# A change to a kernel

A Trainium2 kernel in raw Bass. Each change is traced through the code before it is run; then its result is given, and at the end why.

## The inputs

From the reference program:

~~~python
D_MODEL = 1024
BATCH = 1
SEQ = 512
DEPTH = 1
HEAD_DIM = 64
NSA_HEADS = 8
NSA_KV_HEADS = 2
NSA_GROUP = NSA_HEADS // NSA_KV_HEADS
CMP_LEN = 32
CMP_STRIDE = 16
CMP_HID = 128
SLC_LEN = 64
SLC_TOPN = 16
WINDOW = 512
DSA_HEADS = 8
DSA_KV_RANK = 128
IDX_HEADS = 8
IDX_DIM = 64
DSA_TOPK_MAX = 256
N_EXPERTS = 32
MOE_TOPK = 4
D_EXPERT = 1024
SWIGLU_LIMIT = 7.0
SWIGLU_ALPHA = 1.702
REL_BUCKETS = 32
REL_MAX_DIST = 128
N_BIAS_HEADS = NSA_HEADS + DSA_HEADS
Q_BLOCK = 128
MOE_ROW_BLOCK = 128
NORM_EPS = 1e-6
NEG = -1e30
kernel_name = 'hybrid_nsa_dsa_moe_block'
_drawn_inputs = setup_inputs
def setup_inputs(seed: int = 0) -> dict:
    key = jax.random.key(seed)
    ks = jax.random.split(key, 32)
    L, D, dk = DEPTH, D_MODEL, HEAD_DIM
    d_in = sum(_in_widths())
    f32 = jnp.float32
    def nrm(k, shape, scale):
        return jax.random.normal(k, shape, f32) * scale
    def gain(k, n):
        return 1.0 + 0.02 * jax.random.normal(k, (L, n), f32)
    return {
        'x': jax.random.normal(ks[0], (BATCH, SEQ, D), f32),
        'attn_norm': gain(ks[1], D),
        'w_in': nrm(ks[2], (L, D, d_in), D ** -0.5),
        'nsa_q_norm': gain(ks[3], dk),
        'nsa_k_norm': gain(ks[4], dk),
        'cmp_k_pe': nrm(ks[5], (L, CMP_LEN, dk), 0.1),
        'cmp_k_w1': nrm(ks[6], (L, CMP_LEN * dk, CMP_HID), (CMP_LEN * dk) ** -0.5),
        'cmp_k_b1': nrm(ks[7], (L, CMP_HID), 0.01),
        'cmp_k_w2': nrm(ks[8], (L, CMP_HID, dk), CMP_HID ** -0.5),
        'cmp_v_pe': nrm(ks[9], (L, CMP_LEN, dk), 0.1),
        'cmp_v_w1': nrm(ks[10], (L, CMP_LEN * dk, CMP_HID), (CMP_LEN * dk) ** -0.5),
        'cmp_v_b1': nrm(ks[11], (L, CMP_HID), 0.01),
        'cmp_v_w2': nrm(ks[12], (L, CMP_HID, dk), CMP_HID ** -0.5),
        'dsa_kv_norm': gain(ks[13], DSA_KV_RANK),
        'dsa_w_uk': nrm(ks[14], (L, DSA_KV_RANK, dk), DSA_KV_RANK ** -0.5),
        'dsa_w_uv': nrm(ks[15], (L, DSA_KV_RANK, dk), DSA_KV_RANK ** -0.5),
        'dsa_q_norm': gain(ks[16], dk),
        'dsa_k_norm': gain(ks[17], dk),
        'w_branch_a': nrm(ks[18], (L, NSA_HEADS * dk, D), (NSA_HEADS * dk) ** -0.5),
        'w_branch_b': nrm(ks[19], (L, DSA_HEADS * dk, D), (DSA_HEADS * dk) ** -0.5),
        'w_out': nrm(ks[20], (L, D, D), D ** -0.5),
        'rel_bias': nrm(ks[21], (REL_BUCKETS, N_BIAS_HEADS), 0.2),
        'ffn_norm': gain(ks[22], D),
        'w_router': nrm(ks[23], (L, D, N_EXPERTS), D ** -0.5),
        'b_router': nrm(ks[24], (L, N_EXPERTS), 0.01),
        'w_gate_up': nrm(ks[25], (L, N_EXPERTS, D, 2 * D_EXPERT), D ** -0.5),
        'b_gate_up': nrm(ks[26], (L, N_EXPERTS, 2 * D_EXPERT), 0.01),
        'w_down': nrm(ks[27], (L, N_EXPERTS, D_EXPERT, D), D_EXPERT ** -0.5),
        'b_down': nrm(ks[28], (L, N_EXPERTS, D), 0.01),
    }
def setup_inputs(seed=0):
    import zlib
    import numpy as np
    out = dict(_drawn_inputs(seed))
    spreads = {}
    factors = {'nsa_q_norm': 4.773,
     'nsa_k_norm': 4.259,
     'cmp_k_pe': 3.171,
     'cmp_k_b1': 8.0,
     'cmp_v_b1': 24.83,
     'dsa_kv_norm': 3.247,
     'dsa_q_norm': 3.641,
     'dsa_k_norm': 6.757,
     'b_gate_up': 8.0,
     'b_down': 21.638,
     'cmp_v_pe': 2.919,
     'b_router': 2.78}
    for name, (base, spread) in spreads.items():
        noise = np.random.default_rng([zlib.crc32(name.encode()), seed]).standard_normal(out[name].shape)
        drawn = base * np.exp(spread * noise) if base else spread * noise
        out[name] = __import__('jax').numpy.asarray(drawn.astype(out[name].dtype))
    for name, factor in factors.items():
        out[name] = (out[name] * factor).astype(out[name].dtype)
    return out
~~~

## The kernel

This version passes the check below. Parts that the changes do not touch are left out, as marked.

~~~python
import math
import numpy as np
import concourse.bass as bass
from concourse import mybir
F32 = mybir.dt.float32
F32R = mybir.dt.float32r
I32 = mybir.dt.int32
U32 = mybir.dt.uint32
ALU = mybir.AluOpType
ACT = mybir.ActivationFunctionType
AX = mybir.AxisListType
P = 128
S = 512
NT = S // P
D = 1024
DC = D // P
HD = 64
NH = 8
N_CMP = (S - 32) // 16 + 1
# ... lines 20 to 23 left out
EPS = 1e-6
NE = 32
# ... lines 26 to 33 stand in the diff
    rel = (S - 1) - m
    n = np.maximum(rel, 0)
# ... lines 36 to 42 left out
def pre_moe(nc, io, sb, sem, bank, mem):
    ident, flip = mem["ident"], mem["flip"]
# ... lines 45 to 47 left out
    stat = sb("stat", [P, 4, 32], 17.75)
# ... lines 49 to 102 left out
    oT_lo = sb("oT_lo", [P, 8, S], 188, F32R)
    sig = sb("sig", [P, 2, NT, 512], 108)
    merged = sb("merged", [P, NT, D], 124)
    mT_hi = sb("mT_hi", [P, DC, S], 140, F32R)
    mT_lo = sb("mT_lo", [P, DC, S], 156, F32R)
    x2 = mem["x2"]
    x_loaded = [sem(f"x_loaded{t}") for t in range(NT)]
    gain_loaded, tab_loaded, small_loaded = sem("gain_loaded"), sem("tab_loaded"), sem("small_loaded")
    w_loaded = [sem(f"w_loaded{i}") for i in range(3)]
    consts_made = mem["consts_made"]
    tab_masked, vec_stored = sem("tab_masked"), sem("vec_stored")
# ... lines 114 to 119 stand in the diff
    aux_made, aux_out = sem("aux_made"), sem("aux_out")
# ... lines 121 to 130 left out
    x_reloaded, x2_made = sem("x_reloaded"), mem["x2_made"]
# ... lines 132 to 232 left out
    def pool(pl):
# ... lines 234 to 237 left out
        pl.affine_select(out=ident[:], in_=ident[:], compare_op=ALU.is_equal, fill=0.0, base=0,
                         pattern=[[-1, P]], channel_multiplier=1).then_inc(consts_made, 1)
        pl.affine_select(out=flip[:], in_=flip[:], compare_op=ALU.is_equal, fill=0.0, base=1 - P,
                         pattern=[[1, P]], channel_multiplier=1).then_inc(consts_made, 1)
        pl.affine_select(out=row_ok[:], in_=row_ok[:], compare_op=ALU.is_ge, fill=0.0, base=-31,
                         pattern=[[0, 1]], channel_multiplier=1).then_inc(consts_made, 1)
# ... lines 244 to 249 left out
            src = bass.AP(io["vec_dram"].tensor, 4 * q * 5 * P, [[1, P], [5 * P, 4], [1, S]])
# ... lines 251 to 254 left out
        for qi in range(1, NT):
            pl.wait_ge(idx_added, qi * NH)
            part = score[qi][:, qi * P:(qi + 1) * P]
            pl.affine_select(out=part, in_=part, compare_op=ALU.is_ge, fill=MASKED, base=0,
                             pattern=[[-1, P]], channel_multiplier=1).then_inc(causal_cut, 1)
# ... lines 260 to 281 left out
        def transpose(out, a):
            n = a.shape[0]
            return te.matmul(out, a, ident[0:n, 0:n], is_transpose=True, start=True, stop=True)
# ... lines 285 to 511 left out
    def scalar(ac):
        smalls = [
# ... lines 514 to 518 left out
            (pe[:], io["pe_cols"]), (b1[:], io["b1_cols"]),
            (k_gain[:, 4, :], io["dsa_k_norm"][0].partition_broadcast(P)),
        ] + [(k_gain[:, j, :], io["nsa_k_norm"][0].partition_broadcast(P)) for j in range(4)]
        assert len(smalls) == SMALL_LOADS
        ac.dma_start(tab[0:N_BUCKETS, :], io["rel_bias"]).then_inc(tab_loaded, 16)
        ac.dma_start(hot[:], io["bias_hot"]).then_inc(tab_loaded, 16)
        for dst, src in smalls:
            ac.dma_start(dst, src).then_inc(small_loaded, 16)
        def aux_copy(name, dst, src, func=ACT.Copy, inc=True, **kw):
            ac.wait_ge(aux_made, AUX.index(name) + 1)
            i = ac.activation(dst, src, func, **kw)
# ... lines 530 to 536 stand in the diff
            ac.wait_ge(w_loaded[u % 3], unit_loaded(u))
            if u >= 2:
                ac.wait_ge(proj_step, unit_used(u - 2))
            ac.activation(w_hi[u % 2][:, :, 0:n], w_raw[u % 3][:, :, 0:n], ACT.Copy).then_inc(w_hi_made, 1)
        for t in range(NT):
            ac.wait_ge(x_loaded[t], 16)
# ... lines 543 to 549 stand in the diff
        for j in range(8):
            t, half = j // 2, j % 2
            ac.wait_ge(hT_made, j + 1)
            ac.activation(hT_hi[:, 4 * half:4 * half + 4, t * P:(t + 1) * P],
                          bank[:, j % 4, :].rearrange("p (c q) -> p c q", c=4), ACT.Copy).then_inc(hT_hi_out, 1)
        split_unit(1)
        def wait_bank(g, t):
            ac.wait_ge(proj_step, bank_made(g, t))
        def square_rows(rows):
            ac.activation(junk[:, 0:rows.shape[1] * rows.shape[2]].rearrange("p (a b) -> p a b", a=rows.shape[1]),
                          rows, ACT.Square).then_inc(squared, 1)
        for g in range(NG):
            if g + 1 < NG:
                split_unit(2 * g + 2)
            for t in range(NT):
                wait_bank(g, t)
                b = bank[:, t, :]
                if g == G_CKV:
                    if t == 0:
                        ac.wait_ge(hT_lo_out, 8)
                    ac.activation(ckv_rows[:, t, :], b[:, 0:P], ACT.Copy).then_inc(act_step, 1)
                    ac.activation(iw[:, t, :], b[:, P:P + NH], ACT.Copy, scale=NH ** -0.5).then_inc(proj_out, 1)
                elif g == G_IQ:
                    ac.activation(iqT[:, t, :], b, ACT.Copy).then_inc(proj_out, 1)
                elif g in (G_BQ, G_AQ):
                    rows = bq_rows if g == G_BQ else aq_rows
                    ac.activation(rows[:, t * NH:(t + 1) * NH, :], b.rearrange("p (h d) -> p h d", h=NH), ACT.Copy).then_inc(proj_out, 1)
# ... lines 577 to 603 left out
            elif g == G_AQ:
# ... lines 605 to 608 left out
                root(3, NT * NH)
                ac.wait_ge(aux_made, AUX.index("bqT3") + 1)
                for n in range(N_RELU):
                    w = (n // NH + 2) * P
                    ac.wait_ge(idx_made, n + 1)
                    if n >= 2:
# ... lines 615 to 621 stand in the diff
                    aux_copy(f"aqT{c}", aqT[:, c, :], aux(f"aqT{c}"))
        ac.wait_ge(act_step, 4 + 4 + 8)
        ac.wait_ge(proj_out, 24)
        ac.activation(k_square[:], k_rows[:].rearrange("p t j d -> p (t j) d"), ACT.Square).then_inc(squared, 1)
        root(4, NT * 5)
        for kv in range(2):
            ac.wait_ge(aux_made, AUX.index("hid") + 1)
            i = ac.activation(hidT[:, kv].rearrange("p g j -> p (g j)"), aux("hid")[:, 62 * kv:62 * kv + 62],
                              ACT.Gelu_apprx_tanh, bias=b1[:, kv:kv + 1])
# ... lines 631 to 637 stand in the diff
        v = aux("kcvc")[0:N_CMP, 0:2 * P].rearrange("p (a d) -> p a d", a=4)
# ... lines 639 to 641 left out
        ac.activation(junk[0:N_CMP, 0:P].rearrange("p (a b) -> p a b", a=2), kc_rows[:], ACT.Square).then_inc(squared, 1)
        root(5, 2, N_CMP)
# ... lines 644 to 646 left out
        def move_pT(n):
# ... lines 648 to 657 left out
            ac.activation(dst, src, ACT.Copy).then_inc(pT_out, 1)
# ... lines 659 to 678 left out
        for m_, (kind, ab, c, us) in enumerate(MERGE):
# ... lines 680 to 693 left out
            if m_ == 7:
                for j in range(8):
                    t, half = j // 2, j % 2
                    ac.wait_ge(mT_made, j + 1)
                    ac.activation(mT_hi[:, 4 * half:4 * half + 4, t * P:(t + 1) * P],
                                  bank[:, j, :].rearrange("p (c q) -> p c q", c=4), ACT.Copy).then_inc(mT_hi_out, 1)
# ... lines 700 to 706 left out
    def vector(ve):
        count = [0]
        def step(instruction):
            count[0] += 1
            instruction.then_inc(dve_step, 1)
            ve.wait_ge(dve_step, count[0])
# ... lines 713 to 719 stand in the diff
            sq = junk[:, 0:a * b].rearrange("p (a b) -> p a b", a=a) if sq is None else sq
            ve.wait_ge(squared, NT - 1 + n + 1)
            step(ve.reduce_sum(stat[0:parts, 0, 0:a], sq, axis=AX.X))
            mean(n, a, b, parts)
            inverse(n, a, parts)
            step(ve.tensor_tensor(rows, rows, stat[0:parts, 3, 0:a].unsqueeze(2).to_broadcast([parts, a, b]), ALU.mult))
            ve.tensor_tensor(rows, rows, gain, ALU.mult).then_inc(normed, 1)
        def split_unit(u):
            n = unit_width(u)
# ... lines 729 to 740 stand in the diff
        ve.tensor_scalar(aq_gain[:], aq_gain[:], HD ** -0.5, None, ALU.mult).then_inc(gains_scaled, 1)
        split_unit(0)
        for j in range(8):
# ... lines 744 to 746 left out
            ve.tensor_tensor(hT_lo[v], bank[:, j % 4, :].rearrange("p (c q) -> p c q", c=4), hT_hi[v].bitcast(F32),
                             ALU.subtract).then_inc(hT_lo_out, 1)
# ... lines 749 to 800 left out
        def make_logit(n):
# ... lines 802 to 814 left out
            else:
                add = logit[n % 5][:, 0:w] if n in masks else bias_of(it)
# ... lines 817 to 819 left out
        def scale_p(n):
# ... lines 821 to 834 left out
            else:
                v = logit[n % 5][:, 0:keys(it)]
                g = 3 * it["head"] + {"sel": 1, "win": 2}.get(it["kind"], 0)
                gate = gates[:, it["qi"], g:g + 1]
# ... lines 839 to 845 left out
        for n in range(N_ITEMS + 5):
# ... lines 847 to 854 left out
            if n >= 4:
                for g, gr in enumerate(groups):
                    if gr["last"] == n - 4:
                        ve.wait_ge(o_hi_out, g + 1)
                        dst, src = o_view(oT_lo, g)
                        ve.tensor_tensor(dst, src, o_view(oT_hi, g)[0].bitcast(F32), ALU.subtract).then_inc(o_lo_out, 1)
            if n == EARLY_SPLIT:
                split_unit(P1_UNITS)
        for m_, (kind, ab, c, us) in enumerate(MERGE):
# ... lines 864 to 869 left out
            for t in range(NT):
                src = bank[:, 4 * (m_ % 2) + t, :]
                if kind == BRANCH:
                    ve.wait_ge(gate_out, 4 * (2 * c + ab) + t + 1)
                    ve.wait_ge(proj_step, bank_made(NG + m_, t))
                    if ab == 0:
                        ve.tensor_tensor(merged[:, t, cols], src, sig[:, 0, t, :], ALU.mult).then_inc(branch_out, 1)
                    else:
                        step(ve.tensor_tensor(sig[:, 1, t, :], src, sig[:, 1, t, :], ALU.mult))
                        ve.tensor_tensor(merged[:, t, cols], merged[:, t, cols], sig[:, 1, t, :], ALU.add).then_inc(branch_out, 1)
                elif kind == OUT:
# ... lines 881 to 886 stand in the diff
                    ve.wait_ge(mT_hi_out, j + 1)
                    v = (slice(None), slice(4 * half, 4 * half + 4), slice(t * P, (t + 1) * P))
                    ve.tensor_tensor(mT_lo[v], bank[:, j, :].rearrange("p (c q) -> p c q", c=4), mT_hi[v].bitcast(F32),
# ... lines 890 to 897 stand in the diff
def moe(nc, io, out, sb, sem, bank, mem):
    ident, x2 = mem["ident"], mem["x2"]
# ... lines 900 to 915 stand in the diff
    fstat = sb("fstat", [P, 4, NT], 133.25)
    onehot = sb("onehot", [P, NT, TOPK, NE], 200)
    picked = sb("picked", [P, NT, TOPK, NE], 202)
    logits = sb("logits", [P, NT, NE], 204)
    chosen = sb("chosen", [P, NT, NE], 204.5)
    place = sb("place", [P, NT, NE], 205)
    top_val = sb("top_val", [P, NT, 8], 205.5)
    top_idx = sb("top_idx", [P, NT, 8], 205.75, U32)
# ... lines 924 to 939 stand in the diff
    lo = [sb(f"lo{i}", [P, 2048], 100 + 8 * i, F32R) for i in range(SPLIT)]
    xg = [sb(f"xg{i}", [P, D], 132 + 4 * i) for i in range(2)]
# ... lines 942 to 945 left out
    sg = sb("sg", [P, D], 164)
    lin = sb("lin", [P, D], 168)
    ybuf = [sb(f"ybuf{i}", [P, D], 4 + 4 * i) for i in range(2)]
    glu = sb("glu", [P, D], 12)
    act_rows = sb("act_rows", [P, D], 200)
    pick = [sb(f"pick{i}", [2 * NE, P], 204 + 0.5 * i, F32R) for i in range(2)]
    tok_col = [sb(f"tok_col{i}", [P, 1], 205 + i / 32, I32) for i in range(2)]
    dest_col = [sb(f"dest_col{i}", [P, 1], 205.125 + i / 32, I32) for i in range(2)]
# ... lines 954 to 956 left out
    gain_in, router_in, bias_in = sem("ffn_gain_in"), sem("router_in"), sem("bias_in")
    moe_consts, consts_f = sem("moe_consts"), sem("moe_consts_f")
# ... lines 959 to 965 stand in the diff
    unit_hi, unit_lo, unit_done = sem("unit_hi"), sem("unit_lo"), sem("unit_done")
# ... lines 967 to 974 left out
    busiest_made = sem("busiest_made")
    MORE = SLOTS - 1
# ... lines 977 to 984 left out
    proj_step, after_branches = mem["proj_step"], mem["after_branches"]
# ... lines 986 to 992 stand in the diff
        return 12 * s - 4 if not isinstance(s, int) or s > 0 else 0
# ... lines 994 to 1001 left out
    def more_blocks(eng, body, begin=None):
        eng.wait_ge(busiest_made, 1)
# ... lines 1004 to 1012 left out
    def load_unit(sp, s, m, e_gu, e_dn, m_dn=None):
# ... lines 1014 to 1018 left out
        if m_dn is None and m < GU:
            sp.dma_start(raw[k][:], gate_up[bass.ds(e_gu, 1), :, m, :].rearrange("a p n -> (a p) n")).then_inc(unit_in[k], 16)
        else:
            j = m - GU if m_dn is None else m_dn
            sp.dma_start(raw[k][:].rearrange("p (c n) -> p c n", c=2),
                         down[bass.ds(e_dn, 1), :, 2 * j:2 * j + 2, :].rearrange("a p c n -> (a p) c n")).then_inc(unit_in[k], 16)
    def sync(sp):
        sp.wait_ge(proj_step, after_branches)
        sp.dma_start(b_raw[0:NE, 0:2 * D], io["b_gate_up"][0]).then_inc(bias_in, 16)
        sp.dma_start(b_raw[NE:2 * NE, 0:2 * D], io["b_gate_up"][0]).then_inc(bias_in, 16)
        sp.dma_start(b_raw[0:NE, 2 * D:3 * D], io["b_down"][0]).then_inc(bias_in, 16)
        sp.dma_start(b_raw[NE:2 * NE, 2 * D:3 * D], io["b_down"][0]).then_inc(bias_in, 16)
        for m in range(4):
            load_unit(sp, 0, m, 0, 0)
        sp.wait_ge(mem["mT_lo_out"], 8)
        sp.dma_start(ffn_gain[:], io["ffn_norm"][0].partition_broadcast(P)).then_inc(gain_in, 16)
        sp.dma_start(w_router[:], io["w_router"][0].rearrange("(c p) e -> p c e", p=P)).then_inc(router_in, 16)
        sp.dma_start(b_router[:], io["b_router"][0].partition_broadcast(P)).then_inc(router_in, 16)
        sp.wait_ge(mem["w_lo_made"], mem["n_units"])
        for m in range(4, 6):
            load_unit(sp, 0, m, 0, 0)
# ... lines 1040 to 1047 stand in the diff
        with sp.Fori(0, NE // 2 - 1) as pair:
# ... lines 1049 to 1056 left out
        def more_loads(e, column, n):
            for m in range(GU + DN):
                sp.wait_ge(more_lo, 12 * n + m + 1)
                if m < GU:
                    sp.dma_start(raw[m % RING][:], gate_up[bass.ds(e, 1), :, m, :].rearrange("a p n -> (a p) n"))\
                        .then_inc(more_in[m % RING], 16)
                else:
                    j = m - GU
                    sp.dma_start(raw[m % RING][:].rearrange("p (c n) -> p c n", c=2),
                                 down[bass.ds(e, 1), :, 2 * j:2 * j + 2, :].rearrange("a p c n -> (a p) c n"))\
                        .then_inc(more_in[m % RING], 16)
        more_blocks(sp, more_loads)
    def pool(pl):
        pl.wait_ge(proj_step, after_branches)
# ... lines 1071 to 1077 stand in the diff
        pl.affine_select(out=hot64[:], in_=hot64[:], compare_op=ALU.not_equal, fill=1.0, base=0,
                         pattern=[[-1, NE]], channel_multiplier=1).then_inc(moe_consts, 1)
        pl.wait_ge(moe_consts, 6)
# ... lines 1081 to 1095 stand in the diff
            pl.wait_ge(semaphore, value)
        def token_col(e, p):
            pl.tensor_copy(tok_col[p][:], tokT[:, bass.ds(SLOTS * e, 1)]).then_inc(early_cols, 1)
            pl.wait_ge(early_cols, e + 1)
        def early(e, p):
            pl.indirect_dma_start(xg[p][:], None, io["h2_dram"], bass.IndirectOffsetOnAxis(tok_col[p][:], 0),
                                  bounds_check=S - 1, oob_is_err=False).then_inc(gathered[p], 16)
        def late(e, p):
            pl.tensor_copy(dest_col[p][:], tokT[:, bass.ds(SLOTS * e, 1)]).then_inc(late_cols, 1)
            pl.tensor_copy(gate_col[p][:], gateT[:, bass.ds(SLOTS * e, 1)]).then_inc(late_cols, 1)
            pl.tensor_copy(pick[p][:], hot64[:, bass.ds(e, 1)].to_broadcast([2 * NE, P])).then_inc(late_cols, 1)
        def store(e, p):
            wait_step(y_out, e + 1)
            pl.indirect_dma_start(out_rows, bass.IndirectOffsetOnAxis(dest_col[p][:], 0), ybuf[p][:], None,
# ... lines 1110 to 1116 stand in the diff
        pl.wait_ge(tableT_out, 2)
        pl.wait_ge(h2_stored, 16 * NT)
# ... lines 1119 to 1150 left out
        def more_rows(e, column, n):
# ... lines 1152 to 1154 left out
            pl.tensor_copy(dest_col[0][:], tokT[:, bass.ds(column, 1)]).then_inc(more_cols, 1)
            pl.tensor_copy(pick[0][:], hot64[:, bass.ds(e, 1)].to_broadcast([2 * NE, P])).then_inc(more_cols, 1)
            pl.indirect_dma_start(xg[0][:], None, io["h2_dram"], bass.IndirectOffsetOnAxis(tok_col[0][:], 0),
                                  bounds_check=S - 1, oob_is_err=False).then_inc(more_gathered, 16)
            wait_step(more_y_out, 4 * n + 1)
            pl.indirect_dma_start(out_rows, bass.IndirectOffsetOnAxis(dest_col[0][:], 0), ybuf[0][:], None,
                                  bounds_check=S - 1, oob_is_err=False, compute_op=ALU.add).then_inc(more_stored, 16)
            wait_step(more_stored, 16 * n + 16)
        more_blocks(pl, more_rows)
    def tensor(te):
# ... lines 1165 to 1168 left out
        def transpose(out, a):
            return te.matmul(out, a, ident[:], is_transpose=True, start=True, stop=True)
        for j in range(8):
            t, half = j // 2, j % 2
            te.wait_ge(h2_made, t + 1)
            if j >= 4:
                te.wait_ge(h2T_out, j - 3)
            for c in range(4):
                m = transpose(bank[:, j % 4, c * P:(c + 1) * P], h2[:, t, (4 * half + c) * P:(4 * half + c + 1) * P])
# ... lines 1178 to 1180 left out
        for t in range(NT):
            for k in range(DC):
# ... lines 1183 to 1189 stand in the diff
                m = te.matmul(bank[:, 5, t * NE:(t + 1) * NE], (ones if u < t else tri)[:], chosen[:, u, :],
                              start=u == 0, stop=u == t)
# ... lines 1192 to 1200 stand in the diff
                if not (s_is_first and b < 2 and isinstance(dst_event, int) and dst_event == 0):
# ... lines 1202 to 1272 left out
        def more_products(e, column, n):
# ... lines 1274 to 1296 left out
            for q in range(2):
                i = te.matmul(bank[:, 4 + q, :], pick[0][:], b_parts[:, 2 * D + q * 512:2 * D + q * 512 + 512],
                              start=False, stop=True)
            i.then_inc(more_y, 1)
        more_blocks(te, more_products, begin=lambda: te.sem_inc(more_done, RING))
    def scalar(ac):
        for t in range(NT):
            ac.wait_ge(mem["x2_made"], NT + t + 1)
            if t:
                ac.wait_ge(f_squared, t)
# ... lines 1307 to 1314 stand in the diff
            ac.activation(h2T[:, 4 * half:4 * half + 4, t * P:(t + 1) * P],
                          bank[:, j % 4, :].rearrange("p (c q) -> p c q", c=4), ACT.Copy).then_inc(h2T_out, 1)
        ac.wait_ge(bias_in, 64)
# ... lines 1318 to 1323 stand in the diff
            if not (isinstance(s, int) and s == 0 and m < SPLIT):
                ac.wait_ge(unit_done, first_unit(s) + m - SPLIT + 1)
            ac.activation(hi[k][:], raw[slot(s, m, RAW)][:], ACT.Copy).then_inc(unit_hi, 1)
        def rows_hi(event, dst):
            for b in range(2):
                ac.wait_ge(rowsT_made, event + b + 1)
                ac.activation(dst[:, 4 * b:4 * b + 4, :], bank[:, 6 + b, :].rearrange("p (c q) -> p c q", c=4), ACT.Copy)\
# ... lines 1331 to 1334 left out
        def y_rows(e, p, wait=True):
# ... lines 1336 to 1338 left out
            ac.activation(ybuf[p][:], yb, ACT.Copy, scale=gate_col[p][:]).then_inc(y_out, 1)
        ac.wait_ge(mem["w_lo_made"], mem["n_units"])
        ac.wait_ge(proj_step, after_out)
        ac.wait_ge(tableT_out, 2)
# ... lines 1343 to 1373 left out
        def more_acts(e, column, n):
# ... lines 1375 to 1379 left out
            def splits(first, last):
                for m in range(first, last):
                    ac.wait_ge(more_in[m % RING], 16 * (3 * n + m // RING + 1))
                    ac.wait_ge(more_done, 12 * n + m + 1)
                    ac.activation(hi[m % RING][:], raw[m % RING][:], ACT.Copy).then_inc(more_hi, 1)
# ... lines 1385 to 1389 left out
            splits(GU, GU + DN)
# ... lines 1391 to 1413 stand in the diff
                              b_router[:].unsqueeze(1).to_broadcast([P, NT, NE]), ALU.add))
        for t in range(NT):
            step(ve.max(top_val[:, t, :], logits[:, t, :]))
            step(ve.max_index(top_idx[:, t, :], top_val[:, t, :], logits[:, t, :]))
        step(ve.tensor_copy(top_f[:], top_idx[:, :, 0:TOPK]))
# ... lines 1419 to 1445 stand in the diff
            ve.tensor_tensor(lo[k][:], raw[slot(s, m, RAW)][:], hi[k][:].bitcast(F32), ALU.subtract).then_inc(unit_lo, 1)
        def rows_lo(event, dst, dst_hi):
            for b in range(2):
                ve.wait_ge(rowsT_hi, event + b + 1)
                ve.tensor_tensor(dst[:, 4 * b:4 * b + 4, :], bank[:, 6 + b, :].rearrange("p (c q) -> p c q", c=4),
                                 dst_hi[:, 4 * b:4 * b + 4, :].bitcast(F32), ALU.subtract).then_inc(rowsT_lo, 1)
        def swiglu(s, between=None):
# ... lines 1453 to 1460 left out
            ve.scalar_tensor_tensor(lin[:], lin[:], 1.0, glu[:], ALU.add, ALU.mult).then_inc(lin_made, 1)
            ve.wait_ge(lin_made, 2 * s + 2)
            ve.wait_ge(sg_made, s + 1)
            ve.tensor_tensor(act_rows[:], lin[:], sg[:], ALU.mult).then_inc(act_made, 1)
        for m in range(4):
            split(0, m)
        rows_lo(0, xT_lo[0], xT_hi[0])
        rows_lo(2, xT_lo[1], xT_hi[1])
# ... lines 1469 to 1488 left out
        def more_vectors(e, column, n):
            def rows(first, dst, dst_hi):
                for b in range(2):
                    ve.wait_ge(more_rows_hi, 4 * n + (0 if first else 2) + b + 1)
                    ve.tensor_tensor(dst[:, 4 * b:4 * b + 4, :], bank[:, 6 + b, :].rearrange("p (c q) -> p c q", c=4),
                                     dst_hi[:, 4 * b:4 * b + 4, :].bitcast(F32), ALU.subtract).then_inc(more_rows_lo, 1)
# ... lines 1495 to 1513 left out
        more_blocks(ve, more_vectors, begin=lambda: ve.sem_inc(more_lo, RING))
    return dict(sync=sync, pool=pool, tensor=tensor, scalar=scalar, vector=vector)
def program(nc, io, out):
    base = (nc.sbuf_base + 31) // 32 * 32
    def sb(name, shape, at_kb, dtype=F32):
        return nc.alloc_sbuf_tensor_at(name, shape, dtype, offset=base + int(at_kb * KB))
    bank = nc.alloc_psum_tensor("bank", [P, 8, 512], F32)
    mem = dict(ident=sb("ident", [P, P], 16), flip=sb("flip", [P, P], 16.5), x2=sb("x2", [P, NT, D], 172))
    for n in ("consts_made", "x2_made", "dve_step", "act_step"):
        mem[n] = nc.alloc_semaphore(n)
# ... lines 1524 to 1549 left out
def kernel(**inputs):
# ... lines 1551 to 1554 left out
    arrays["pe_cols"] = np.ascontiguousarray(np.stack(
        [np.asarray(inputs[n]).reshape(16, P).T for n in ("cmp_k_pe", "cmp_v_pe")], axis=1))
    arrays["b1_cols"] = np.ascontiguousarray(np.stack(
# ... lines 1558 to 1564 stand in the diff
    return run_bass_kernel_spmd(nc, [arrays], core_ids=[0]).results[0]["out"]
~~~

## The check

Each version is built for the chip and then run in the instruction-level simulator with its race detector on. The run must end, and the outputs must be finite and agree with the reference within bounds. A version can fail by a data race, a semaphore race, a deadlock, NaN or inf, wrong values, a read of memory that it has not written, or a refusal by the build. The simulator fills memory that was never written with NaN and refuses most reads of bytes that still belong to an earlier tile.

## Change 1, to the kernel above

~~~diff
--- before.py
+++ after.py
@@ -26,8 +26,6 @@
 TOPK = 4
 BLOCK_ROWS = 128
 SLOTS = S // BLOCK_ROWS
-N_PAIRS = S * TOPK
-PAD_PAIR = 4096
 KB = 1024
 def bias_one_hot():
     m = np.arange(5 * P)
@@ -114,6 +112,7 @@
     hankel_loaded = [sem(f"hankel_loaded{i}") for i in range(2)]
     ik_copied, w1_loaded, c_copied = sem("ik_copied"), sem("w1_loaded"), sem("c_copied")
     squared, mean_made, root_made, normed = sem("squared"), sem("mean_made"), sem("root_made"), sem("normed")
+    h_mean, h_root = sem("h_mean"), sem("h_root")
     hT_made, hT_lo_out, hT_hi_out = sem("hT_made"), sem("hT_lo_out"), sem("hT_hi_out")
     w_hi_made, w_lo_made = sem("w_hi_made"), sem("w_lo_made")
     proj_step, proj_out = sem("proj_step"), sem("proj_out")
@@ -530,7 +529,7 @@
             if inc:
                 i.then_inc(aux_out, 1)
         def root(n, cols, rows=P):
-            ac.wait_ge(mean_made, n + 1)
+            ac.wait_ge(mean_made, n)
             ac.activation(stat[0:rows, 2, 0:cols], stat[0:rows, 1, 0:cols], ACT.Sqrt).then_inc(root_made, 1)
         def split_unit(u):
             n = unit_width(u)
@@ -543,7 +542,8 @@
             if t >= 1:
                 ac.wait_ge(squared, t)
             ac.activation(square[:], x_in[:, t, :], ACT.Square, accum_out=stat[:, 0, t:t + 1]).then_inc(squared, 1)
-        root(0, NT)
+            ac.wait_ge(h_mean, t + 1)
+            ac.activation(stat[:, 2, t:t + 1], stat[:, 1, t:t + 1], ACT.Sqrt).then_inc(h_root, 1)
         aux_copy("vec0", vec[:, 0:512], aux("vec0")[0:2 * NH, 0:512])
         aux_copy("vec1", vec[:, 512:5 * P], aux("vec1")[0:2 * NH, 0:P])
         split_unit(0)
@@ -615,7 +615,7 @@
                         ac.wait_ge(idx_added, n - 1)
                     ac.activation(idx_act[n % 2][:, 0:w], bank[:, 4 + n % 2, 0:w], ACT.Relu, scale=HD ** -0.5).then_inc(idx_relu, 1)
             elif g == G_CS:
-                ac.wait_ge(mean_made, 4)
+                ac.wait_ge(mean_made, 3)
                 aux_copy("ck", craw[0][:], aux("ck"))
                 aux_copy("cv", craw[1][:], aux("cv"))
                 for c in range(4):
@@ -631,7 +631,7 @@
         i.then_inc(aux_out, 1)
         def copy_kT(j):
             if j == 0:
-                ac.wait_ge(mean_made, 5)
+                ac.wait_ge(mean_made, 4)
             aux_copy(f"kT{j}", kT[:, j, :], aux(f"kT{j}"))
         copy_kT(0)
         copy_kT(1)
@@ -713,7 +713,7 @@
         def mean(n, cols, width, rows=P):
             ve.tensor_scalar(stat[0:rows, 1, 0:cols], stat[0:rows, 0, 0:cols], 1.0 / width, EPS, ALU.mult, ALU.add)                .then_inc(mean_made, 1)
         def inverse(n, cols, rows=P):
-            ve.wait_ge(root_made, n + 1)
+            ve.wait_ge(root_made, n)
             step(ve.reciprocal(stat[0:rows, 3, 0:cols], stat[0:rows, 2, 0:cols]))
         def norm_rows(n, rows, gain, sq=None, parts=P):
             _, a, b = rows.shape
@@ -729,12 +729,14 @@
             ve.wait_ge(w_hi_made, u + 1)
             ve.tensor_tensor(w_lo[u % 2][:, :, 0:n], w_raw[u % 3][:, :, 0:n], w_hi[u % 2][:, :, 0:n].bitcast(F32),
                              ALU.subtract).then_inc(w_lo_made, 1)
+        mem["step"] = step
         ve.memset(tab[N_BUCKETS:N_BUCKETS + 1, :], MASKED).then_inc(tab_masked, 1)
-        ve.wait_ge(squared, NT)
-        mean(0, NT, D)
-        inverse(0, NT)
-        ve.wait_ge(gain_loaded, 16)
         for t in range(NT):
+            ve.wait_ge(squared, t + 1)
+            ve.tensor_scalar(stat[:, 1, t:t + 1], stat[:, 0, t:t + 1], 1.0 / D, EPS, ALU.mult, ALU.add).then_inc(h_mean, 1)
+            ve.wait_ge(h_root, t + 1)
+            step(ve.reciprocal(stat[:, 3, t:t + 1], stat[:, 2, t:t + 1]))
+            ve.wait_ge(gain_loaded, 16)
             ve.scalar_tensor_tensor(h_rows[:, t, :], x_in[:, t, :], stat[:, 3, t:t + 1], attn_gain[:], ALU.mult, ALU.mult)                .then_inc(normed, 1)
         ve.wait_ge(small_loaded, 16 * SMALL_LOADS)
         ve.tensor_scalar(bq_gain[:], bq_gain[:], HD ** -0.5, None, ALU.mult).then_inc(gains_scaled, 1)
@@ -881,6 +883,8 @@
                     ve.wait_ge(x_reloaded, 16)
                     ve.wait_ge(proj_step, bank_made(NG + m_, t))
                     ve.tensor_tensor(x2[:, t, cols], src, x2[:, t, cols], ALU.add).then_inc(x2_made, 1)
+                    if c == 1 and t > 0:
+                        mem["norm_x2"](ve, t - 1)
             if m_ == 7:
                 for j in range(8):
                     t, half = j // 2, j % 2
@@ -890,8 +894,6 @@
                                      ALU.subtract).then_inc(mT_lo_out, 1)
             for u in following[1:]:
                 split_unit(u)
-        mem["dve_count"] = count
-        mem["step"] = step
     mem.update(proj_step=proj_step, mT_lo_out=mT_lo_out, w_lo_made=w_lo_made, n_units=N_UNITS,
                after_branches=steps_before[NG + 8], after_out=steps_before[NG + 10])
     return dict(sync=sync, pool=pool, tensor=tensor, scalar=scalar, vector=vector)
@@ -900,16 +902,14 @@
     dve_step = mem["dve_step"]
     tri = sb("tri", [P, P], 0)
     ones = sb("ones", [P, P], 0.5)
-    pairT = sb("pairT", [P, P], 1, I32)
     tokT = sb("tokT", [P, P], 1.5, I32)
     gateT = sb("gateT", [P, P], 2)
     hot64 = sb("hot64", [2 * NE, NE], 2.5)
-    table_sb = sb("table_sb", [P, P, 2], 2.75)
     b_raw = sb("b_raw", [2 * NE, 3 * D], 4)
     b_parts = sb("b_parts", [2 * NE, 3 * D], 188, F32R)
     ffn_gain = sb("ffn_gain", [P, D], 124)
     square = sb("ffn_square", [P, D], 128)
-    h2 = sb("h2", [P, NT, D], 140)
+    h2 = sb("h2", [P, NT, D], 108)
     h2T = sb("h2T", [P, DC, S], 156)
     w_router = sb("w_router_sb", [P, DC, NE], 132)
     b_router = sb("b_router_sb", [P, NE], 133)
@@ -924,16 +924,18 @@
     top_f = sb("top_f", [P, NT, TOPK], 206)
     gate = sb("gate", [P, NT, TOPK], 206.125)
     gate_sum = sb("gate_sum", [P, NT], 206.25)
-    dest_f = sb("dest_f", [P, NT * TOPK], 206.375)
-    dest = sb("dest", [P, NT * TOPK], 206.5, I32)
-    payload = sb("payload", [P, NT, TOPK, 2], 206.625)
-    iota_e = sb("iota_e", [P, NE], 206.875)
-    iota_i = sb("iota_i", [P, NE], 207, I32)
-    iota_slot = sb("iota_slot", [P, NE], 207.25)
+    row_of = sb("row_of", [P, NT * TOPK], 206.375)
+    token_i = sb("token_i", [P, NT, TOPK], 206.5, I32)
+    token_f = sb("token_f", [P, NT, TOPK], 206.625)
+    gate_lo = sb("gate_lo", [P, NT, TOPK], 206.75)
+    gate_hi = sb("gate_hi", [P, NT, TOPK], 206.875, F32R)
+    iota_row_i = sb("iota_row_i", [P, S], 136, I32)
+    iota_row = sb("iota_row", [P, S], 100)
+    row_hot = sb("row_hot", [P, NT * TOPK, S], 68, F32R)
+    entries = sb("entries", [P, NT * TOPK, 3, NE], 102, F32R)
+    table = sb("table", [3 * NE, S], 140)
     busiest_f = sb("busiest_f", [P, 1], 3.75)
     busiest = sb("busiest", [P, 1], 3.78125, I32)
-    pad = sb("pad", [P, 2 * P], 136)
-    pair_i = sb("pair_i", [P, NT, TOPK], 137, I32)
     RAW, SPLIT = 6, 4
     raw = [sb(f"raw{i}", [P, 2048], 20 + 8 * i) for i in range(RAW)]
     hi = [sb(f"hi{i}", [P, 2048], 68 + 8 * i, F32R) for i in range(SPLIT)]
@@ -959,7 +961,8 @@
     f_squared, f_mean, f_root, h2_made, h2_stored = sem("f_squared"), sem("f_mean"), sem("f_root"), sem("h2_made"), sem("h2_stored")
     h2T_made, h2T_out, logits_made = sem("h2T_made"), sem("h2T_out"), sem("logits_made")
     gate_diff, gate_exp, chosen_made, place_made = sem("gate_diff"), sem("gate_exp"), sem("chosen_made"), sem("place_made")
-    padded, dest_made, tabled, table_in = sem("padded"), sem("dest_made"), sem("tabled"), sem("table_in")
+    entries_made, row_hot_made = sem("entries_made"), sem("row_hot_made")
+    table_made, table_out = sem("table_made"), sem("table_out")
     tableT_made, tableT_out = sem("tableT_made"), sem("tableT_out")
     b_hi_made, b_parts_made = sem("b_hi_made"), sem("b_parts_made")
     unit_in = [sem(f"unit_in{i}") for i in range(RAW)]
@@ -986,7 +989,6 @@
     after_out = mem["after_out"]
     gate_up = io["w_gate_up"][0].rearrange("e (c p) n -> e p c n", p=P)
     down = io["w_down"][0].rearrange("e (c p) n -> e p c n", p=P)
-    table = io["table"]
     out_rows = out[0]
     GU, DN = DC, DC // 2
     def first_unit(s):
@@ -1040,8 +1042,6 @@
         for t in range(NT):
             sp.wait_ge(h2_made, t + 1)
             sp.dma_start(io["h2_dram"][t * P:(t + 1) * P, :], h2[:, t, :]).then_inc(h2_stored, 16)
-        sp.wait_ge(tabled, 16 * NT * TOPK)
-        sp.dma_start(table_sb[:].rearrange("p r c -> p (r c)"), table.rearrange("(b r) c -> b (r c)", r=P)).then_inc(table_in, 16)
         for m in range(6, 8):
             load_unit(sp, 0, m, 0, 0)
         sp.dma_start(out_rows.rearrange("(t p) d -> p t d", p=P), x2[:]).then_inc(x2_stored, 16)
@@ -1071,7 +1071,7 @@
         pl.memset(tri[:], 1.0).then_inc(moe_consts, 1)
         pl.memset(ones[:], 1.0).then_inc(moe_consts, 1)
         pl.memset(hot64[:], 0.0).then_inc(moe_consts, 1)
-        pl.iota(iota_i[:], pattern=[[1, NE]], base=0, channel_multiplier=0).then_inc(moe_consts, 1)
+        pl.iota(token_i[:], pattern=[[P, NT], [0, TOPK]], base=-S, channel_multiplier=1).then_inc(moe_consts, 1)
         pl.wait_ge(moe_consts, 4)
         pl.affine_select(out=tri[:], in_=tri[:], compare_op=ALU.is_gt, fill=0.0, base=0,
                          pattern=[[1, P]], channel_multiplier=-1).then_inc(moe_consts, 1)
@@ -1081,15 +1081,7 @@
         pl.affine_select(out=hot64[:], in_=hot64[:], compare_op=ALU.not_equal, fill=1.0, base=-NE,
                          pattern=[[-1, NE]], channel_multiplier=1).then_inc(moe_consts, 1)
         pl.wait_ge(mem["mT_lo_out"], 8)
-        pl.memset(pad[:], float(PAD_PAIR)).then_inc(moe_consts, 1)
-        pl.iota(pair_i[:], pattern=[[P, NT], [S, TOPK]], base=0, channel_multiplier=1).then_inc(moe_consts, 1)
-        pl.wait_ge(moe_consts, 9)
-        pl.dma_start(table.rearrange("(b r) c -> b (r c)", r=P), pad[:]).then_inc(padded, 16)
-        pl.wait_ge(padded, 16)
-        pl.wait_ge(dest_made, 1)
-        for j in range(NT * TOPK):
-            pl.indirect_dma_start(table, bass.IndirectOffsetOnAxis(dest[:, j:j + 1], 0),
-                                  payload[:, j // TOPK, j % TOPK, :], None).then_inc(tabled, 16)
+        pl.iota(iota_row_i[:], pattern=[[1, S]], base=0, channel_multiplier=0).then_inc(moe_consts, 1)
         def wait_step(semaphore, value, met=(b_parts_made, 1)):
             value = value if isinstance(value, int) else pl.snap(value)
             pl.wait_ge(*met)
@@ -1110,7 +1102,7 @@
                                   bounds_check=S - 1, oob_is_err=False, compute_op=ALU.add).then_inc(y_stored[p], 16)
         def stored_before(e, p):
             wait_step(y_stored[p], 8 * (e - p))
-        pl.wait_ge(dest_made, 1)
+        pl.wait_ge(table_out, 1)
         pl.memset(xg[0][:], 0.0).then_inc(xg_cleared, 1)
         pl.memset(xg[1][:], 0.0).then_inc(xg_cleared, 1)
         pl.wait_ge(xg_cleared, 2)
@@ -1183,7 +1175,7 @@
                 m = te.matmul(bank[:, 4, t * NE:(t + 1) * NE], h2T[:, k, t * P:(t + 1) * P], w_router[:, k, :],
                               start=k == 0, stop=k == DC - 1)
         m.then_inc(logits_made, 1)
-        te.wait_ge(moe_consts, 9)
+        te.wait_ge(moe_consts, 7)
         te.wait_ge(chosen_made, 1)
         for t in range(NT):
             for u in range(t + 1):
@@ -1192,9 +1184,16 @@
         for u in range(NT):
             m = te.matmul(bank[:, 5, NT * NE:(NT + 1) * NE], ones[:], chosen[:, u, :], start=u == 0, stop=u == NT - 1)
         m.then_inc(place_made, 1)
-        te.wait_ge(table_in, 16)
-        for c in range(2):
-            m = transpose(bank[:, 4, c * P:(c + 1) * P], table_sb[:, :, c])
+        te.wait_ge(entries_made, 3)
+        for j in range(NT * TOPK):
+            te.wait_ge(row_hot_made, j + 1)
+            m = te.matmul(bank[0:3 * NE, 6, :], entries[:, j].rearrange("p c e -> p (c e)"), row_hot[:, j, :],
+                          start=j == 0, stop=j == NT * TOPK - 1)
+        m.then_inc(table_made, 1)
+        te.wait_ge(table_out, 1)
+        for b in range(SLOTS):
+            m = te.matmul(bank[:, 4, b * 3 * NE:(b + 1) * 3 * NE], table[:, b * P:(b + 1) * P], ident[0:3 * NE, 0:3 * NE],
+                          is_transpose=True, start=True, stop=True)
         m.then_inc(tableT_made, 1)
         def rows_out(dst_event, src, s_is_first):
             for b in range(2):
@@ -1307,8 +1306,8 @@
             else:
                 ac.wait_ge(mem["mT_lo_out"], 8)
             ac.activation(square[:], x2[:, t, :], ACT.Square, accum_out=fstat[:, 0, t:t + 1]).then_inc(f_squared, 1)
-        ac.wait_ge(f_mean, 1)
-        ac.activation(fstat[:, 2, :], fstat[:, 1, :], ACT.Sqrt).then_inc(f_root, 1)
+            ac.wait_ge(f_mean, t + 1)
+            ac.activation(fstat[:, 2, t:t + 1], fstat[:, 1, t:t + 1], ACT.Sqrt).then_inc(f_root, 1)
         for j in range(8):
             t, half = j // 2, j % 2
             ac.wait_ge(h2T_made, j + 1)
@@ -1318,6 +1317,8 @@
         ac.activation(b_parts[:], b_raw[:], ACT.Copy).then_inc(b_hi_made, 1)
         ac.wait_ge(gate_diff, 1)
         ac.activation(gate[:], gate[:], ACT.Exp).then_inc(gate_exp, 1)
+        ac.wait_ge(table_made, 1)
+        ac.activation(table[:], bank[0:3 * NE, 6, :], ACT.Copy).then_inc(table_out, 1)
         def split(s, m):
             k = slot(s, m, SPLIT)
             ac.wait_ge(unit_in[slot(s, m, RAW)], unit_loaded(s, m))
@@ -1391,23 +1392,26 @@
             ac.wait_ge(more_y, n + 1)
             ac.activation(ybuf[0][:], yb, ACT.Copy, scale=gate_col[0][:]).then_inc(more_y_out, 4)
         more_blocks(ac, more_acts)
+    def norm_x2(ve, t):
+        step = mem["step"]
+        ve.wait_ge(f_squared, t + 1)
+        ve.tensor_scalar(fstat[:, 1, t:t + 1], fstat[:, 0, t:t + 1], 1.0 / D, EPS, ALU.mult, ALU.add).then_inc(f_mean, 1)
+        ve.wait_ge(f_root, t + 1)
+        step(ve.reciprocal(fstat[:, 3, t:t + 1], fstat[:, 2, t:t + 1]))
+        ve.wait_ge(gain_in, 16)
+        ve.scalar_tensor_tensor(h2[:, t, :], x2[:, t, :], fstat[:, 3, t:t + 1], ffn_gain[:], ALU.mult, ALU.mult)\
+            .then_inc(h2_made, 1)
+    mem["norm_x2"] = norm_x2
     def vector(ve):
         step = mem["step"]
-        ve.wait_ge(f_squared, NT)
-        ve.tensor_scalar(fstat[:, 1, :], fstat[:, 0, :], 1.0 / D, EPS, ALU.mult, ALU.add).then_inc(f_mean, 1)
-        ve.wait_ge(f_root, 1)
-        step(ve.reciprocal(fstat[:, 3, :], fstat[:, 2, :]))
-        ve.wait_ge(gain_in, 16)
-        for t in range(NT):
-            ve.scalar_tensor_tensor(h2[:, t, :], x2[:, t, :], fstat[:, 3, t:t + 1], ffn_gain[:], ALU.mult, ALU.mult)\
-                .then_inc(h2_made, 1)
+        norm_x2(ve, NT - 1)
         ve.wait_ge(b_hi_made, 1)
         ve.tensor_tensor(b_parts[NE:2 * NE, :], b_raw[NE:2 * NE, :], b_parts[NE:2 * NE, :].bitcast(F32), ALU.subtract)\
             .then_inc(b_parts_made, 1)
-        ve.wait_ge(moe_consts, 9)
-        step(ve.tensor_copy(iota_e[:], iota_i[:]))
-        step(ve.tensor_scalar(iota_slot[:], iota_e[:], float(S), None, ALU.mult))
-        ve.tensor_copy(payload[:, :, :, 0], pair_i[:])
+        ve.wait_ge(moe_consts, 8)
+        ve.wait_ge(proj_step, after_out)
+        step(ve.tensor_copy(iota_row[:], iota_row_i[:]))
+        step(ve.tensor_copy(token_f[:], token_i[:]))
         ve.wait_ge(router_in, 32)
         ve.wait_ge(logits_made, 1)
         step(ve.tensor_tensor(logits[:], bank[:, 4, 0:NT * NE].rearrange("p (t e) -> p t e", t=NT),
@@ -1419,27 +1423,35 @@
         ve.tensor_tensor(gate[:], top_val[:, :, 0:TOPK], top_val[:, :, 0:1].to_broadcast([P, NT, TOPK]), ALU.subtract)\
             .then_inc(gate_diff, 1)
         step(ve.tensor_tensor(onehot[:].rearrange("p t k e -> p (t k) e"),
-                              iota_e[:].unsqueeze(1).to_broadcast([P, NT * TOPK, NE]),
+                              iota_row[:, 0:NE].unsqueeze(1).to_broadcast([P, NT * TOPK, NE]),
                               top_f[:].rearrange("p t k -> p (t k)").unsqueeze(2).to_broadcast([P, NT * TOPK, NE]), ALU.is_equal))
         ve.reduce_sum(chosen[:], onehot[:].rearrange("p t k e -> p t e k"), axis=AX.X).then_inc(chosen_made, 1)
         ve.wait_ge(gate_exp, 1)
         step(ve.reduce_sum(gate_sum[:], gate[:], axis=AX.X))
         step(ve.reciprocal(gate_sum[:], gate_sum[:]))
-        step(ve.tensor_tensor(payload[:, :, :, 1], gate[:], gate_sum[:].unsqueeze(2).to_broadcast([P, NT, TOPK]), ALU.mult))
+        step(ve.tensor_tensor(gate[:], gate[:], gate_sum[:].unsqueeze(2).to_broadcast([P, NT, TOPK]), ALU.mult))
+        step(ve.tensor_copy(gate_hi[:], gate[:]))
+        step(ve.tensor_tensor(gate_lo[:], gate[:], gate_hi[:].bitcast(F32), ALU.subtract))
+        for part, value in enumerate((token_f[:], gate_hi[:].bitcast(F32), gate_lo[:])):
+            ve.tensor_tensor(entries[:, :, part, :], onehot[:].rearrange("p t k e -> p (t k) e"),
+                             value.rearrange("p t k -> p (t k)").unsqueeze(2).to_broadcast([P, NT * TOPK, NE]), ALU.mult)\
+                .then_inc(entries_made, 1)
         ve.wait_ge(place_made, 1)
-        step(ve.tensor_tensor(place[:], bank[:, 5, 0:NT * NE].rearrange("p (t e) -> p t e", t=NT),
-                              iota_slot[:].unsqueeze(1).to_broadcast([P, NT, NE]), ALU.add))
-        step(ve.reduce_max(busiest_f[:], bank[:, 5, NT * NE:(NT + 1) * NE], axis=AX.X))
-        ve.tensor_copy(busiest[:], busiest_f[:]).then_inc(busiest_made, 1)
+        step(ve.tensor_copy(place[:], bank[:, 5, 0:NT * NE].rearrange("p (t e) -> p t e", t=NT)))
         for t in range(NT):
             last = ve.tensor_tensor(picked[:, t], onehot[:, t], place[:, t, :].unsqueeze(1).to_broadcast([P, TOPK, NE]), ALU.mult)
         step(last)
-        step(ve.reduce_sum(dest_f[:], picked[:].rearrange("p t k e -> p (t k) e"), axis=AX.X))
-        ve.tensor_copy(dest[:], dest_f[:]).then_inc(dest_made, 1)
+        step(ve.reduce_sum(row_of[:], picked[:].rearrange("p t k e -> p (t k) e"), axis=AX.X))
+        for j in range(NT * TOPK):
+            ve.tensor_scalar(row_hot[:, j, :], iota_row[:], row_of[:, j:j + 1], None, ALU.is_equal).then_inc(row_hot_made, 1)
+        step(ve.reduce_max(busiest_f[:], bank[:, 5, NT * NE:(NT + 1) * NE], axis=AX.X))
+        ve.tensor_copy(busiest[:], busiest_f[:]).then_inc(busiest_made, 1)
         ve.wait_ge(tableT_made, 1)
-        step(ve.tensor_copy(pairT[:], bank[:, 4, 0:P]))
-        ve.tensor_copy(gateT[:], bank[:, 4, P:2 * P]).then_inc(tableT_out, 1)
-        ve.tensor_single_scalar(tokT[:], pairT[:], PAD_PAIR + S - 1, ALU.bitwise_and).then_inc(tableT_out, 1)
+        tableT = bank[:, 4, 0:SLOTS * 3 * NE].rearrange("p (b c e) -> p c e b", b=SLOTS, c=3)
+        ve.tensor_scalar(tokT[:].rearrange("p (e b) -> p e b", b=SLOTS), tableT[:, 0], float(S), None, ALU.add).then_inc(tableT_out, 1)
+        step(ve.tensor_copy(gateT[:].rearrange("p (e b) -> p e b", b=SLOTS), tableT[:, 1]))
+        ve.tensor_tensor(gateT[:].rearrange("p (e b) -> p e b", b=SLOTS), gateT[:].rearrange("p (e b) -> p e b", b=SLOTS),
+                         tableT[:, 2], ALU.add).then_inc(tableT_out, 1)
         def split(s, m):
             k = slot(s, m, SPLIT)
             ve.wait_ge(unit_hi, first_unit(s) + m + 1)
@@ -1558,7 +1570,7 @@
         [np.asarray(inputs[n]).reshape(P) for n in ("cmp_k_b1", "cmp_v_b1")], axis=1))
     arrays["bias_hot"] = bias_one_hot()
     io = {n: nc.dram_tensor(n, a.shape, mybir.dt.from_np(a.dtype), kind="ExternalInput").ap() for n, a in arrays.items()}
-    for n, shape in (("vec_dram", (2 * NH, 5 * P)), ("h2_dram", (S, D)), ("table", (NE * S, 2))):
+    for n, shape in (("vec_dram", (2 * NH, 5 * P)), ("h2_dram", (S, D))):
         io[n] = nc.dram_tensor(n, shape, F32, kind="Internal").ap()
     out = nc.dram_tensor("out", (1, S, D), F32, kind="ExternalOutput").ap()
     program(nc, io, out)
~~~

### Trace

1. Hunks in order.
- `N_PAIRS` and `PAD_PAIR` go.
- `h_mean` and `h_root` are new. The first norm runs per row block; `mean_made` and `root_made` thresholds drop by one.
- `mem["step"]` is set early, and `norm_x2` is called inside the last OUT merge.
- `pairT`, `table_sb`, `dest`, `payload`, `pad` go; `h2` moves from 140 to 108 KB; `iota_row_i`, `iota_row`, `row_hot`, `entries`, `table` are added.
- The sync and pool table traffic goes. Pool makes `token_i` and `iota_row_i`; it now waits for `table_out` instead of `dest_made`.
- Tensor builds the table in bank 6 and transposes it into bank 4. Scalar copies it and takes per-block roots. Vector builds the entries and the table columns.

2. First norm. For t = 0, scalar squares (`squared` 1), vector makes the mean (`h_mean` 1), scalar takes the root (`h_root` 1), vector inverts. For t = 3 the values are 4, 4, 4. Is there a cycle? Vector has only a `tab` memset in front, so each wait is fed by an earlier instruction of the other engine. `root(1)` now waits for `mean_made` 1, the first `mean` left. `root(5)` waits for 5. `squared` still counts four first, so `NT - 1 + n + 1` is right.

3. `norm_x2` in the merge. At c == 1, t = 1, vector adds x2 block 1, then waits for `f_squared` 1. Scalar needs `x2_made` 5 for that, which is m_ = 8's four plus block 0. The last trip leaves block 3 to `norm_x2(ve, NT - 1)`. The functions are found at emission: `mem["step"]` is set before the merge, and `mem["norm_x2"]` when `moe` runs. Does the gain arrive? Sync loads it after `mT_lo_out` 8, made at m_ = 7. No cycle in the printed lines.

4. PSUM with earlier h2. Tensor's transposes write banks 0 to 3 after `h2_made`; vector read those banks at m_ = 8, earlier in its stream, and `h2_made` carries that order. Bank 4 was read by vector at m_ = 9, t = 0, before `h2_made` 1. Bank 6 is written after `entries_made` 3, past all merge reads. Tensor waits for `table_out` before going on, so scalar's read of bank 6 precedes later use.

5. Pool counts. Four initial increments, one for `tri`, two for `hot64`, one for `iota_row_i`: 8. Vector waits for 8. Tensor waits for 7 and needs `tri` and `ones`; the pool's `pl.wait_ge(moe_consts, 6)` already covers `tri`.

6. New extents in KB. `row_hot`: 16*512*4 B = 32, so 68 to 100. `iota_row` 100 to 102. `entries`: 16*3*32*4 = 6144 B, 102 to 108. `h2` 108 to 124. `ffn_gain` 124 to 128. `iota_row_i` 136 to 138. `table` 140 to 142. None of these meet one another. Before writing 68 to 108, vector has `ve.wait_ge(proj_step, after_out)`. `sig` at 108 to 124 was last read by vector itself at the branch merges. The attention buffers' other addresses are left out.

7. Table arithmetic. An empty cell is 0, and tokT becomes 512, which `bounds_check=S - 1` rejects. A filled cell holds token - 512, plus 512 gives the token. The matmul is [128, 96] by [128, 512] into 96 partitions of one bank. The transposes fill 4*96 = 384 columns of bank 4. The view "p (b c e) -> p c e b" lands at column 4e + b, which matches `SLOTS * e`. Gate is hi plus lo. Each row has one contributor, so values hold. `tableT_out` still totals 2, the second after `step`. Operands are legal: a [P, 1] fp32 scalar, one PSUM input per vector instruction.

8. Reuse of 68 to 100 by `hi`. Scalar waits for `table_made` before any split, and all reads of `row_hot` end there. `lo[0]` (100 to 108) replaces `iota_row` and `entries`; vector waits for `tableT_made` first. Both close. `xg` at 132 to 140 is cleared after `table_out`, past the reads of `w_router`, `b_router` and `iota_row_i`.

9. Reuse of 108 to 124. `lo[1]` is 108 to 116 and `lo[2]` is 116 to 124, exactly the new `h2`. Tensor's reads of h2 precede `tableT_made`. The other reader is `sp.dma_start(io["h2_dram"][t * P:(t + 1) * P, :], h2[:, t, :]).then_inc(h2_stored, 16)`. Who waits for `h2_stored` before vector's `split(0, 1)`?
- Vector waits for `tableT_made`, then `unit_hi` 2, then writes `lo[1]`. Neither `norm_x2` nor the table chain has `h2_stored`.
- Scalar's `split(0, 1)` waits for `unit_in[1]`; that load was issued before the h2 stores. `unit_done` is skipped for s = 0, m < 4.
- Tensor's chain to `tableT_made` is h2, router, entries, row_hot, `table_out`; no store completion.
- The only printed wait is `pl.wait_ge(h2_stored, 16 * NT)`, reaching other engines through the gathers and `rowsT_made`.

10. Could that reach the split through scalar? Lines 1343 to 1373 are left out. Vector prints the four splits before `rows_lo(0, ...)`. If scalar ran both `rows_hi` calls before its splits, tensor's second row transpose into banks 6 and 7 would presumably need `rows_lo` of the first, behind the splits on vector: a cycle. So at most the first row copy could come ahead, and the diff adds no wait there. At 140 the old h2 had no overlap with `lo`, so the earlier layout needed none.

11. Is a DMA issued early enough safe? The Trainium skill's DMA page says the ordering a kernel has is the completion semaphore at its full count; issue order is no substitute. Blocks 0 to 3 of h2 may still be read when vector writes `lo[1]`.

12. Weighing: counts, banks and arithmetic close. The fault is vector's write of `lo[1]` and `lo[2]` over h2 with no printed order after the h2 store's reads. The race detector should report this write-after-read; only an unseen scalar wait could save it. The forecast is a data race.

Verdict before the run: it fails with a data race (chance of passing: 24 in 100).

### Result

The version failed with a data race.

~~~text
RaceCondition: Single-core race (core 0)
WRITE(lo1_176) without proper synchronization with prior op READ(h2_138) that updates h2_stored to 16, but this WRITE only waited on h2_stored >= 0. The prior op is SDMA packets on HWDGE queue of SP (qSPDynamicHW) engines 0,1,2,3,4,5,6,7,8,9,10,11,12,13,14,15 (#51 on engine 0).
Prior Instruction I-310 :  SP DMACopy wait:S[h2_made]>=1 out=[dt.float32@h2_dram_set:[[1024, 128], [1, 1024]]] in=[dt.float32@h2_138_set:[[4096, 128], [1, 1024]]] queue=qSPDynamicHW mode=Copy oob_is_err=True cce_op=AluOpType.bypass single_packet=False ant_dge_precooked=True  update:S[h2_stored]+=16
Current Instruction I-9259 : DVE TensorTensor wait:S[unit_hi]>=2 out=[dt.float32r@lo1_176_set:[[2048, 128], [1, 2048]]] in=[dt.float32@raw1_166_set:[[2048, 128], [1, 2048]], dt.float32@hi1_172_set:[[2048, 128], [1, 2048]]] op=AluOpType.subtract  update:S[unit_lo]++1
~~~

## Trying a fix

Step 9 found it. `lo1_176` is `lo[1]`, `h2_138` is `h2`; `h2_stored` 16 ends block 0's store, and I-9259 waits only for `unit_hi` 2. Vector needs all four stores, 64, before `split(0, 1)` and `split(0, 2)`; one wait before the loop covers both.

~~~diff
--- before.py
+++ after.py
@@ -1475,4 +1475,5 @@
             ve.wait_ge(sg_made, s + 1)
             ve.tensor_tensor(act_rows[:], lin[:], sg[:], ALU.mult).then_inc(act_made, 1)
+        ve.wait_ge(h2_stored, 16 * NT)
         for m in range(4):
             split(0, m)
~~~

Four stores of 16 give 64, the full count, so every read of `h2` has ended before vector writes `lo[1]` or `lo[2]`. The stores need only `h2_made`, which vector has already raised, and they stand before the loads of m = 6 and 7, so no cycle shows in the printed lines. What remains is a fault the race hid, in a later reuse or in the new table's values; that keeps the chance below certainty. Chance of passing: 85 in 100.

The patched version passed the check.

The pass confirms that `h2` and `lo` were the only fault the check saw; the patched version was not run on a chip. The patch cures the race. Standing before the loop, it also holds `split(0, 0)`, which never touches `h2`; a wait between `split(0, 0)` and `split(0, 1)` would order the same bytes. The forecast's "need only `h2_made`" is false: sync first passes `sp.wait_ge(mem["w_lo_made"], mem["n_units"])`, which vector has met by then, and the `load_unit` calls in front of the stores may wait too, in lines left out. The pass shows that no cycle closes there.

## Why change 1 failed

The rule that decides the case is on the Trainium skill's DMA page: the order that a kernel has after a DMA comes from its completion semaphore, and at the full count all its data has landed, so its reads have ended. Before the change the address protected these lines, since `h2` at 140 to 156 met no `lo` buffer. A chip is exposed too: a late store would put split residues into `h2_dram`, which the expert gathers read. How often it would be late was not run.

The trace in hindsight. Step 9 decided it, and its account of the missing wait holds. Step 10 guessed at left-out scalar lines ("presumably"); the failing run settles that doubt, since no unseen wait gave the order. The first run stopped at one pair, so it did not show the race of `lo[2]` with the later stores; that follows from the addresses, and the wait in the patched version covers it.

To carry over. When a buffer moves to another address, list its readers, DMA stores among them, and check that the next writer of those bytes is ordered after each store's full completion count, by its own wait or through another engine's. A wait for the compute that shared the buffer does not give that order, unless that compute was itself ordered after the store's completion.
